# A change to a kernel

A Trainium2 kernel in raw Bass. Each change is traced through the code before it is run; then its result is given, and at the end why.

## The inputs

From the reference program:

~~~python
D_MODEL = 1024
BATCH = 1
SEQ = 512
DEPTH = 2
HEAD_DIM = 64
N_HEADS_A = 8
N_HEADS_B = 8
N_KV_HEADS_B = 2
DILATED_BRANCHES = ((128, 1), (512, 4), (2048, 16))
WINDOW_B = 128
REL_BUCKETS = 32
REL_MAX_DIST = 1024
N_REL_HEADS = N_HEADS_A + N_HEADS_B
D_ATTN_IN = (3 * N_HEADS_A + N_HEADS_B + 2 * N_KV_HEADS_B) * HEAD_DIM
D_ATTN_OUT = (N_HEADS_A + N_HEADS_B) * HEAD_DIM
RWKV_HEAD = 64
RWKV_HEADS = D_MODEL // RWKV_HEAD
DECAY_LORA = 64
AAA_LORA = 64
GATE_LORA = 128
D_FF = 4 * D_MODEL
N_ATTN_LAYERS = (DEPTH + 1) // 2
N_RWKV_LAYERS = DEPTH // 2
NORM_EPS = 1e-6
GN_EPS = 64e-5
NEG_INF = -1e30
F32 = jnp.float32
DEPTH_2 = 1
PLE_DIM = 256
S5_WIDTH = 512
S5_GROUP = 16
S5_GROUPS = S5_WIDTH // S5_GROUP
S5_STATE = 64
S5_DT_MIN = 1e-3
S5_DT_MAX = 1e-1
LRU_WIDTH = 1280
LRU_HEADS = 10
LRU_HEAD_DIM = LRU_WIDTH // LRU_HEADS
LRU_C = 8.0
CONV_WIDTH = 4
IN_COLS = 2 * S5_WIDTH + 2 * LRU_WIDTH + 2 * D_MODEL
_drawn_inputs = setup_inputs
def setup_inputs(seed=0):
    out = dict(first_inputs(seed))
    for name, value in second_inputs(seed + 1).items():
        if name != "x":
            out[name + "_2"] = value
    return out
def setup_inputs(seed=0):
    import zlib
    import numpy as np
    out = dict(_drawn_inputs(seed))
    spreads = {}
    factors = {'attn_sink': 8.0,
     'rk_gn_b': 4.613,
     'rk_w1': 5.709,
     'rk_w2': 6.013,
     's5_a_re_2': 64.0,
     's5_a_im_2': 37.576,
     's5_log_dt_2': 45.056,
     's5_b_re_2': 52.864,
     's5_b_im_2': 54.632,
     's5_c_re_2': 52.768,
     's5_c_im_2': 51.952,
     'conv_b_2': 5.697,
     'lru_b_a_2': 44.761,
     'lru_b_x_2': 8.0,
     'g_post_2': 2.849}
    for name, (base, spread) in spreads.items():
        noise = np.random.default_rng([zlib.crc32(name.encode()), seed]).standard_normal(out[name].shape)
        drawn = base * np.exp(spread * noise) if base else spread * noise
        out[name] = __import__('jax').numpy.asarray(drawn.astype(out[name].dtype))
    for name, factor in factors.items():
        out[name] = (out[name] * factor).astype(out[name].dtype)
    return out
~~~

## The kernel

This version passes the check below. Parts that the changes do not touch are left out, as marked.

~~~python
from contextlib import ExitStack
import numpy as np
import concourse.bass as bass
from concourse import mybir
P = 128
SEQ = 512
D = 1024
DT = D // P
FF = 4 * D
FT = FF // P
HEAD = 64
NORM_EPS = 1e-6
GN_EPS = 64e-5
NEG = -1e30
ARENA = 30800
# ... lines 16 to 19 left out
CH = 64
# ... lines 21 to 23 left out
ST = S5G * S5N // P
XT = S5W // P
LRUW = 1280
LT = LRUW // P
CONV = 4
# ... lines 29 to 37 left out
LPAD = SEQ + CONV - 1
# ... lines 39 to 43 left out
DENSE = [
# ... lines 45 to 49 left out
    ("w_in", 40, DT), ("w_in_end", 2 * XT + 2 * LT + 2 * DT - 40, DT), ("glu", 2 * XT, XT), ("w_bs", DT, XT),
    ("lru", 2 * LT, 1), ("w_bl", DT, LT), ("w_out", DT, DT), ("ple", DT, PLE // P), ("gate", DT, DT),
]
SPLIT = {"qk", "v", "attn_out", "w_in", "w_in_end", "up0a", "down0a", "up0b", "down0b", "up1a", "down1a", "up1b", "down1b"}
# ... lines 54 to 66 left out
FIRST_BLOCK, FIRST_TILE, LAST_TILE, SPLIT_COUNT = plan()
# ... lines 68 to 71 left out
for _name, _n in [("norm_g", 8 * DT), ("mu_prev", 6 * DT), ("mu_next", 6 * DT), ("k_k", DT), ("k_a", DT),
                  ("r_k", DT), ("gn_w", DT), ("gn_b", DT), ("w0", 2 * DT), ("a0", 2 * DT), ("g_pre", DT),
                  ("g_post", DT), ("a_re", ST), ("a_im", ST), ("log_dt", ST), ("s5_d", XT),
                  ("conv_w", CONV * LT), ("conv_b", LT), ("b_a", LT), ("b_x", LT), ("lam", LT),
# ... lines 76 to 87 left out
def constants():
# ... lines 89 to 98 left out
    row, col = np.arange(CH)[:, None], np.arange(CH)[None, :]
    def both(m):
        return np.concatenate([m, m], axis=0)
    def level(rows_first, l):
        w = 1 << l
        same = (row // (2 * w)) == (col // (2 * w))
        low, high = (row, col) if rows_first else (col, row)
        return same & (low // w % 2 == 0) & (high // w % 2 == 1)
    put("eye", both(np.eye(CH)))
    put("incl", np.concatenate([both(row <= col), both(row >= col)], axis=1))
    put("strict", np.concatenate([both(row < col), both(row > col)], axis=1))
# ... lines 110 to 127 left out
STOPS = {"attn": "up0a", "mlp": "lora_w", "rwkv": "up1a", "mlp1": "w_in"}
def program(nc, t, out, stop=None):
    ctx = ExitStack()
    with ctx:
# ... lines 132 to 134 left out
        def sem(name):
            if name not in sems:
                sems[name] = ctx.enter_context(nc.semaphore(name))
            return sems[name]
# ... lines 139 to 151 left out
        der = sb("der", 6 * DT + DT + 8 * ST + 2 * LT)
        s5c = sb("s5c", ST * 2 * 32)
# ... lines 154 to 168 left out
        def bank(b, width=SEQ):
            return ps[:, b * SEQ:b * SEQ + width]
        def tile(buf, i):
            return buf[:, bass.ts(i, SEQ)]
        def u_tile(i, shift=0):
            return u[:, bass.ds(i * PAD + 1 + shift, SEQ)]
        def u_lo_tile(i):
            return u_lo[:, bass.ds(i * PAD + 1, SEQ)]
        def col(name, i=0):
            return cols[:, bass.ds(COLS[name] + i, 1)]
        def const(name, i=0, width=P):
            return consts[:, CONSTS[name] + i * width:CONSTS[name] + (i + 1) * width]
        def square_tile(n, x):
            return u_tile(x) if n % 2 else sq[:, x % 2 * SEQ:(x % 2 + 1) * SEQ]
        def chunks(a):
            return a.rearrange("p (c s) -> p c s", c=NCH)
        def mask(name, i):
# ... lines 186 to 192 stand in the diff
        stage0 = top[0]
        qT = take(DT * SEQ)
        kT = take(5 * SEQ)
        vtok = take(4 * 640)
        attnT = take(DT * SEQ)
        bias = [take(SINK_W) for _ in range(4)]
        q_st = [take(SEQ) for _ in range(2)]
        k_st = take(SEQ)
        s_sb = [take(SEQ) for _ in range(2)]
        p_sb = [take(SEQ) for _ in range(2)]
        pt_sb = [take(SEQ) for _ in range(2)]
        o_tok = [take(P) for _ in range(2)]
        line_sb, line_const = attnT[0:16, 0:2 * SEQ], attnT[0:16, 2 * SEQ:4 * SEQ]
        rel_sb, onehot = attnT[0:32, 4 * SEQ:4 * SEQ + 16], attnT[0:32, 5 * SEQ:7 * SEQ]
        bias0 = stage0 + (DT + 5 + DT) * SEQ + 4 * 640
        attn_u_hi = take_rounded("attn_u_hi", DT * SEQ)
        attnT_lo = rounded("attnT_lo", arena, DT * SEQ, bias0 - DT * SEQ)
        attnT_hi = rounded("attnT_hi", arena, DT * SEQ, top[0] - DT * SEQ)
        s5_in = arena[:, bias0:bias0 + ST * 64]
        s5_t = [arena[:, bias0 + ST * (64 + 32 * n):bias0 + ST * (96 + 32 * n)] for n in range(2)]
        tmp0 = bias0 + ST * 128
# ... lines 214 to 246 left out
                for q in range(2):
                    prev, n, nxt = [lambda per, c=0, k=k: r * (2 * per) + (k * per + c) for k in (q, q + 1, q + 2)]
                    body(1 - q, n, prev, nxt)
            body((DT - 1) % 2, fixed(DT - 1), fixed(DT - 2), None)
        def pair_tile(buf, n):
            return buf[:, bass.ds(n(SEQ), SEQ)]
        def pair_col(name, n, d=0):
            return cols[:, bass.ds(n(1, COLS[name] + d * DT), 1)]
        top[0] = stage0
        in_u_hi = rounded("in_u_hi", arena, DT * SEQ)
        s5x = take(XT * SEQ)
        s5g = take(XT * SEQ)
        lrug = take(LT * SEQ)
        gs = take(DT * SEQ)
        gl = take(DT * SEQ)
        lrux = take(LT * LPAD)
        free0 = [take(SEQ) for _ in range((ARENA - top[0]) // SEQ)]
        sgt = free0[0:2]
# ... lines 265 to 271 stand in the diff
        def tmp(n):
            return arena[:, tmp0 + n * ST:tmp0 + (n + 1) * ST]
        y_ready, y_taken = sem("y_ready"), sem("y_taken")
        landed = [sem(f"weights_landed_{s}") for s in range(RING)]
        block = ctx.enter_context(nc.Block())
        @block.sync
        def _(sp):
            def stream(first, end):
                b = first
                while b < end:
                    step, m = None, 1
                    while b >= RING and b + RING * (m + 1) <= end:
                        now = [LAST_TILE[b + RING * m + j - RING] for j in range(RING)]
                        was = [LAST_TILE[b + RING * (m - 1) + j - RING] for j in range(RING)]
                        gaps = {x - y for x, y in zip(now, was)}
                        if len(gaps) != 1 or step not in (None, min(gaps)):
                            break
                        step, m = min(gaps), m + 1
                    if m >= 2:
                        with sp.Fori(0, m) as i:
                            for j in range(RING):
                                sp.wait_ge(y_ready, i * step + LAST_TILE[b + j - RING])
# ... lines 294 to 298 left out
                    else:
                        if b >= RING:
                            sp.wait_ge(y_ready, LAST_TILE[b - RING])
# ... lines 302 to 311 left out
            stream(0, FIRST_BLOCK["attn_out"] + RING)
# ... lines 313 to 325 left out
            if stop in ("attn", "mlp"):
                stream(FIRST_BLOCK["attn_out"] + RING, FIRST_BLOCK[STOPS[stop]])
                return
            stream(FIRST_BLOCK["attn_out"] + RING, FIRST_BLOCK["o"])
# ... lines 330 to 332 left out
            sp.wait_ge(y_ready, FIRST_TILE["r"])
# ... lines 334 to 338 left out
            if stop in ("rwkv", "mlp1"):
                stream(FIRST_BLOCK["o"], FIRST_BLOCK[STOPS[stop]])
                return
            stream(FIRST_BLOCK["o"], NBLOCKS)
        @block.tensor
        def _(pe):
            def dense(name, rhs, steps=1, rhs_ready=None, first=0, count=None):
                n, k = SHAPE[name]
                per = n // steps
                b0, t0 = FIRST_BLOCK[name], FIRST_TILE[name]
                def step(i):
                    for j in range(per):
                        if t0 + j >= 2:
                            pe.wait_ge(y_taken, i * per + (t0 + j - 1))
# ... lines 353 to 373 left out
                        mm.then_inc(y_ready, 1)
# ... lines 375 to 380 left out
            def mean_square(n):
                for x in range(DT):
                    pe.wait_ge(sem("sq_ready"), DT * n + x + 1)
                    if x == 0 and n:
                        pe.wait_ge(sem("rms_ready"), n)
# ... lines 386 to 398 left out
            t0, b0 = FIRST_TILE["v"], FIRST_BLOCK["qk"]
            for j in range(5):
                pe.wait_ge(y_taken, t0 + j - 1)
# ... lines 402 to 414 left out
                mm.then_inc(y_ready, 1)
            pe.wait_ge(y_taken, FIRST_TILE["attn_out"])
# ... lines 417 to 474 left out
            def mlp(n, first_norm):
                mean_square(first_norm)
                for half, part in enumerate("ab"):
                    dense(f"up{n}{part}", lambda x: (tile(mlp_u_hi, x), u_lo_tile(x)), steps=2,
                          rhs_ready=split_tile(n + 1))
                    dense(f"down{n}{part}", lambda x: (tile(mid_hi, x), tile(mid_lo, x)), steps=4, rhs_ready=lambda j, x: (
# ... lines 481 to 489 left out
            for x in range(DT):
                pe.wait_ge(sem("kk_squared"), x + 1)
                if x == 0:
                    pe.wait_ge(y_taken, FIRST_TILE["o"])
# ... lines 494 to 583 left out
                        each(B[d], R[d]["TT"], R[d]["X"]).then_inc(sem("dt_ready"), 1)
# ... lines 585 to 662 left out
            dense("w_in", lambda x: (tile(in_u_hi, x), u_lo_tile(x)), steps=5, rhs_ready=split_tile(3))
            dense("w_in_end", lambda x: (tile(in_u_hi, x), u_lo_tile(x)))
            pe.wait_ge(sem("s5b_landed"), 16)
            pe.wait_ge(y_taken, FIRST_TILE["glu"])
# ... lines 667 to 675 left out
            for j in range(ST):
                if j >= 2:
                    pe.wait_ge(sem("s5_in_taken"), 4 * (j - 1))
                for x in range(2):
                    nc.tensor.matmul(bank(2 + 2 * (j % 2) + x), s5b[:, (2 * j + x) * P:(2 * j + x + 1) * P],
                                     tile(s5x, j // 4), start=True, stop=True).then_inc(sem("s5_in"), 1)
                if j >= 1:
                    s5_out(j - 1)
            s5_out(ST - 1)
            dense("glu", lambda x: tile(s5x, x),
                  rhs_ready=lambda j, x: pe.wait_ge(sem("gelu_ready"), x + 1) if j == 0 else None)
            dense("w_bs", lambda x: tile(s5g, x),
                  rhs_ready=lambda j, x: pe.wait_ge(sem("s5_gated"), x + 1) if j == 0 else None)
            t0, b0 = FIRST_TILE["lru"], FIRST_BLOCK["lru"]
            for n in range(2 * LT):
                pe.wait_ge(y_taken, t0 + n - 1)
# ... lines 692 to 695 left out
                pe.wait_ge(sem("conv_ready"), n // 2 + 1)
                nc.tensor.matmul(bank((t0 + n) % 2), ring[:, at:at + P], conv[n // 2], start=True, stop=True
                                 ).then_inc(y_ready, 1)
# ... lines 699 to 708 left out
        def _(act):
# ... lines 710 to 721 left out
            def root_mean(n):
# ... lines 723 to 725 left out
                nc.scalar.activation(rstd[:, :], bank(7), ACT.Sqrt, bias=const("eps", 0, 1)).then_inc(sem("rms_ready"), 1)
# ... lines 727 to 734 left out
            def take_out(name, n, dst=wbuf, splits=False):
                for x in range(DT):
                    if splits and x + AHEAD < DT:
                        split_high(FIRST_BLOCK[name] + x + AHEAD)
                    act.wait_ge(y_ready, FIRST_TILE[name] + x + 1)
                    squares(n, x, bank((FIRST_TILE[name] + x) % 2))
                    nc.scalar.activation(tile(dst, x), bank((FIRST_TILE[name] + x) % 2), ACT.Copy).then_inc(y_taken, 1)
                root_mean(n)
            def take_tile(name, x, dst, func=ACT.Copy, **kw):
                act.wait_ge(y_ready, FIRST_TILE[name] + x + 1)
                nc.scalar.activation(dst, bank((FIRST_TILE[name] + x) % 2), func, **kw).then_inc(y_taken, 1)
            act.wait_ge(sem("cols_loaded"), 16)
            act.wait_ge(sem("consts_loaded"), 16)
            nc.scalar.activation(derived(DT_, ST), cols[:, COLS["log_dt"]:COLS["log_dt"] + ST], ACT.Exp
                                 ).then_inc(sem("dt_exp"), 1)
            act.wait_ge(sem("s5_angles"), 1)
            nc.scalar.activation(derived(MAG, ST), derived(X_, ST), ACT.Exp).then_inc(sem("s5_exp"), 1)
            nc.scalar.activation(tmp(0), derived(X_, ST), ACT.Tanh, scale=0.5).then_inc(sem("s5_exp"), 1)
            nc.scalar.activation(tmp(1), derived(TH_, ST), ACT.Sin).then_inc(sem("s5_exp"), 1)
            nc.scalar.activation(tmp(2), derived(TH_, ST), ACT.Sin, scale=0.5).then_inc(sem("s5_exp"), 1)
            act.wait_ge(sem("lam_abs"), 1)
            nc.scalar.activation(tmp(10)[:, 0:LT], tmp(9)[:, 0:LT], ACT.Exp, scale=-1.0).then_inc(sem("lam_exp"), 1)
# ... lines 757 to 762 left out
            for x in range(DT):
                split_high(x + AHEAD)
                take_tile("qk", x, tile(qT, x), scale=float(HEAD) ** -0.5)
# ... lines 766 to 771 left out
            with act.Fori(0, 4) as i:
                def exponent(n):
# ... lines 774 to 778 left out
                    nc.scalar.activation(p_sb[n % 2], s_sb[n % 2], ACT.Exp, bias=small[:, 4 + r:5 + r],
                                         accum_out=small[:, 8 + r:9 + r]).then_inc(sem("p_ready"), 1)
                    nc.scalar.activation(small[:, 12 + r:13 + r], col("sink", head), ACT.Exp,
                                         bias=small[:, 4 + r:5 + r]).then_inc(sem("sink_ready"), 1)
                def output(n):
# ... lines 784 to 788 left out
                    nc.scalar.activation(o_tok[m % 2][:, n % 2 * HEAD:(n % 2 + 1) * HEAD],
                                         bank(6 + n % 2, HEAD), ACT.Copy,
                                         scale=small[:, 16 + r:17 + r]).then_inc(sem("o_taken"), 1)
# ... lines 792 to 817 left out
            def mlp(n, first_norm):
                for b in range(AHEAD):
                    split_high(FIRST_BLOCK[f"up{n}a"] + b)
                pre_norm(first_norm)
                split_u_high(first_norm, mlp_u_hi)
                for half, part in enumerate("ab"):
                    t0, b0 = FIRST_TILE[f"up{n}{part}"], FIRST_BLOCK[f"up{n}{part}"]
                    with act.Fori(0, 2) as i:
                        for j in range(8):
                            split_high(b0 + j + AHEAD, i, 8)
                            act.wait_ge(y_ready, i * 8 + (t0 + j + 1))
                            nc.scalar.activation(relu[j % 2], bank((t0 + j) % 2), ACT.Relu).then_inc(sem("relu_ready"), 1)
                            act.wait_ge(y_taken, i * 8 + (t0 + j + 1))
                            at = bass.ds(i * (8 * SEQ) + j * SEQ, SEQ)
                            nc.scalar.activation(mid_hi[:, at], mid[:, at], ACT.Copy).then_inc(sem("mid_high"), 1)
                    t0, b0 = FIRST_TILE[f"down{n}{part}"], FIRST_BLOCK[f"down{n}{part}"]
                    for x in range(DT):
# ... lines 835 to 837 left out
                        if half == 0:
                            act.wait_ge(y_ready, t0 + x + 1)
                            nc.scalar.activation(tile(wbuf, x), bank((t0 + x) % 2), ACT.Copy).then_inc(y_taken, 1)
                        else:
                            act.wait_ge(y_taken, t0 + x + 1)
# ... lines 843 to 850 left out
            for m, c in enumerate([1, 4, 5, 0, 2, 3]):
                if m >= 2:
                    name = ["lora_w", "lora_a", "lora_g", "r"][m - 2]
                    act.wait_ge(y_ready, FIRST_TILE[name] + SHAPE[name][0])
                for x in range(DT):
# ... lines 856 to 858 left out
                    nc.scalar.activation(tile(mixb[m % 2], x), u_tile(x), ACT.Copy, scale=der[:, at:at + 1]
# ... lines 860 to 874 left out
            for x in range(DT):
                if x >= 2:
                    act.wait_ge(sem("kk_summed"), x - 1)
                nc.scalar.activation(sq[:, x % 2 * SEQ:(x % 2 + 1) * SEQ], tile(kTr, x), ACT.Square,
                                     scale=col("k_k", x)).then_inc(sem("kk_squared"), 1)
                if x >= 1:
                    act.wait_ge(sem("kk_clamped"), x)
                    nc.scalar.activation(tile(kk, x - 1), tile(kk, x - 1), ACT.Sqrt).then_inc(sem("kk_root"), 1)
            act.wait_ge(sem("kk_clamped"), DT)
            nc.scalar.activation(tile(kk, DT - 1), tile(kk, DT - 1), ACT.Sqrt).then_inc(sem("kk_root"), 1)
            def take_turned(dst, src, name):
                for c in range(2):
                    for e in range(2):
                        to = dst.rearrange("p (b c s) -> p b c s", c=2, s=CH)[e * HEAD:(e + 1) * HEAD, :, c, :]
                        of = src.rearrange("p (b e s) -> p b e s", e=2, s=CH)[c * CH:(c + 1) * CH, :, e, :]
                        ins = nc.scalar.activation(to, of, ACT.Copy)
                ins.then_inc(sem(name), 1)
            def features(n, F, step):
# ... lines 893 to 902 left out
                if step == 1:
                    for d in range(2):
                        act.wait_ge(sem("decay_summed"), n(2, d + 1))
                        nc.scalar.activation(F[d]["ka"], F[d]["ro"], ACT.Exp, scale=DECAY).then_inc(sem("decays_ready"), 1)
                        nc.scalar.activation(F[d]["al"], F[d]["al"], ACT.Exp, scale=-DECAY).then_inc(sem("decays_ready"), 1)
                        act.wait_ge(sem("decays_ready"), n(6, 3 * d + 1))
                        nc.scalar.activation(F[d]["ro"], F[d]["ro"], ACT.Exp, scale=-DECAY).then_inc(sem("decays_ready"), 1)
# ... lines 910 to 913 left out
            def out_deviations(n, F):
                for d in range(2):
                    act.wait_ge(sem("var_ready"), n(2, d + 1))
                    nc.scalar.activation(F[d]["ka"], bank(4 * d + 3), ACT.Sqrt, bias=const("eps", 1, 1)
# ... lines 918 to 969 left out
            for b in range(AHEAD):
                split_high(FIRST_BLOCK["w_in"] + b)
            pre_norm(8)
            split_u_high(8, in_u_hi)
            tiles = ([("s5x", x) for x in range(XT)] + [("s5g", x) for x in range(XT)]
                     + [("lrux", x) for x in range(LT)] + [("lrug", x) for x in range(LT)]
                     + [("gs", x) for x in range(DT)] + [("gl", x) for x in range(DT)])
            t0 = FIRST_TILE["w_in"]
            gated = []
            for n, (name, x) in enumerate(tiles):
                if n + AHEAD < len(tiles):
                    split_high(FIRST_BLOCK["w_in"] + n + AHEAD)
                act.wait_ge(y_ready, t0 + n + 1)
                src = bank((t0 + n) % 2)
                if name in ("s5g", "lrug"):
                    if len(gated) >= 2:
                        act.wait_ge(y_taken, t0 + gated[-2] + 1)
# ... lines 987 to 989 left out
                if n in (2 * XT, 2 * XT + 2 * LT):
                    act.wait_ge(y_taken, t0 + n)
                if name == "s5x":
                    nc.scalar.activation(tile(s5x, x), src, ACT.Copy).then_inc(y_taken, 1)
                elif name == "lrux":
                    nc.scalar.activation(lrux[:, x * LPAD + CONV - 1:(x + 1) * LPAD], src, ACT.Copy).then_inc(y_taken, 1)
                else:
                    nc.scalar.activation(tile(gs if name == "gs" else gl, x), src, ACT.Sigmoid).then_inc(y_taken, 1)
            act.dma_start(s5b, t["s5_b"]).then_inc(sem("s5b_landed"), 16)
            for j in range(ST):
                v = V[j % 2]
                act.wait_ge(sem("s5_phase"), j + 1)
                nc.scalar.activation(v["S"], v["A"], ACT.Sin, scale=TWO_PI).then_inc(sem("s5_sine"), 1)
                nc.scalar.activation(v["C"], v["A"], ACT.Sin, scale=TWO_PI / 2).then_inc(sem("s5_sine"), 1)
            for x in range(XT):
                act.wait_ge(sem("s5_skipped"), x + 1)
                nc.scalar.activation(tile(s5x, x), tile(s5x, x), ACT.Gelu_apprx_tanh).then_inc(sem("gelu_ready"), 1)
            act.wait_ge(sem("gelu_ready"), XT)
            t0 = FIRST_TILE["glu"]
            for x in range(XT):
                act.wait_ge(y_ready, t0 + 2 * x + 1)
                if x >= 2:
                    act.wait_ge(sem("s5_gated"), x - 1)
                nc.scalar.activation(sgt[x % 2], bank((t0 + 2 * x) % 2), ACT.Sigmoid).then_inc(sem("glu_sigmoid"), 1)
            t0 = FIRST_TILE["lru"]
            act.wait_ge(y_taken, t0)
            for x in range(LT):
                act.wait_ge(y_ready, t0 + 2 * x + 1)
                nc.scalar.activation(rate[x], bank((t0 + 2 * x) % 2), ACT.Sigmoid, bias=col("b_a", x)).then_inc(y_taken, 1)
                act.wait_ge(y_ready, t0 + 2 * x + 2)
                if x >= 2:
# ... lines 1021 to 1032 stand in the diff
            for x in range(DT):
                take_tile("ple", x, tile(gl, x))
            for x in range(DT):
                act.wait_ge(y_ready, FIRST_TILE["gate"] + x + 1)
                if x >= 2:
                    act.wait_ge(sem("gated"), x - 1)
                nc.scalar.activation(sgt[x % 2], bank((FIRST_TILE["gate"] + x) % 2), ACT.Sigmoid).then_inc(y_taken, 1)
            for x in range(DT):
                act.wait_ge(sem("final"), x + 1)
                act.dma_start(out[:, x * SEQ:(x + 1) * SEQ], tile(gl, x)).then_inc(sem("out_stored"), 16)
            act.wait_ge(sem("out_stored"), 16 * DT)
        @block.vector
        def _(dve):
            V_ = nc.vector
            steps = [0]
            def link(ins):
                steps[0] += 1
                ins.then_inc(sem("param_step"), 1)
                dve.wait_ge(sem("param_step"), steps[0])
            def normalise(n, g, x_of, out_of):
                dve.wait_ge(sem("rms_ready"), n + 1)
                V_.reciprocal(rstd[:, :], rstd[:, :]).then_inc(sem("rstd_ready"), 1)
                dve.wait_ge(sem("rstd_ready"), n + 1)
                for x in range(DT):
                    V_.scalar_tensor_tensor(out=out_of(x), in0=x_of(x), scalar=col(g[0], g[1] + x), in1=rstd[:, :],
# ... lines 1058 to 1068 left out
            for half in range(2):
                at = slice(half * SEQ, (half + 1) * SEQ)
                V_.tensor_tensor(line_sb[:, at], bank(5 + half)[0:16, :], line_const[:, at], ALU.add
# ... lines 1072 to 1076 left out
            TT, TS, STT = V_.tensor_tensor, V_.tensor_scalar, V_.scalar_tensor_tensor
            TT(derived(X_, ST), cs("a_re", ST), derived(DT_, ST), ALU.mult).then_inc(sem("param_x"), 1)
            link(TT(derived(TH_, ST), cs("a_im", ST), derived(DT_, ST), ALU.mult))
            th = derived(TH_, ST)
            link(TS(tmp(3), th, 1.0 / TWO_PI, ROUND, ALU.mult, ALU.add))
            link(TS(tmp(3), tmp(3), -ROUND, None, ALU.add))
            for part in TURN_PARTS:
                link(STT(out=th, in0=tmp(3), scalar=-part, in1=th, op0=ALU.mult, op1=ALU.add))
            dve.wait_ge(sem("param_x"), 1)
            TS(th, th, PI_BELOW, -PI_BELOW, ALU.min, ALU.max).then_inc(sem("s5_angles"), 1)
            dve.wait_ge(sem("s5_angles"), 1)
            link(TS(tmp(4), th, 1.0 / TWO_PI, None, ALU.mult))
            link(TS(tmp(5), tmp(4), ROUND12, None, ALU.add))
            link(TS(derived(PHH, ST), tmp(5), -ROUND12, None, ALU.add))
            link(TT(derived(PHL, ST), tmp(4), derived(PHH, ST), ALU.subtract))
            dve.wait_ge(sem("s5_exp"), 4)
            t_, sin_, sh_ = tmp(0), tmp(1), tmp(2)
            link(TS(tmp(3), t_, -1.0, 1.0, ALU.mult, ALU.add))
            link(V_.reciprocal(tmp(3), tmp(3)))
            link(STT(out=t_, in0=t_, scalar=2.0, in1=tmp(3), op0=ALU.mult, op1=ALU.mult))
            link(TT(sh_, sh_, sh_, ALU.mult))
            link(TS(tmp(3), sh_, -2.0, 1.0, ALU.mult, ALU.add))
            link(TT(tmp(3), tmp(3), t_, ALU.mult))
            link(STT(out=tmp(3), in0=sh_, scalar=-2.0, in1=tmp(3), op0=ALU.mult, op1=ALU.add))
            link(TT(tmp(4), derived(MAG, ST), sin_, ALU.mult))
            re, im = cs("a_re", ST), cs("a_im", ST)
# ... lines 1103 to 1105 left out
            link(V_.reciprocal(tmp(5), tmp(5)))
# ... lines 1107 to 1109 left out
            link(TT(derived(ZRE, ST), tmp(6), tmp(5), ALU.mult))
# ... lines 1111 to 1113 left out
            link(TT(derived(ZIM, ST), tmp(6), tmp(5), ALU.mult))
            dve.wait_ge(sem("s5_c_loaded"), 16)
            cin = s5_in.rearrange("p (j r n) -> p j r n", j=ST, r=2)
            cout = s5c[:, :].rearrange("p (j r n) -> p j r n", j=ST, r=2)
            ca, cb = [a.rearrange("p (j n) -> p j n", j=ST) for a in s5_t]
            zre = derived(ZRE, ST).unsqueeze(2).to_broadcast([P, ST, 32])
            zim = derived(ZIM, ST).unsqueeze(2).to_broadcast([P, ST, 32])
            link(TT(ca, cin[:, :, 0, :], zre, ALU.mult))
            link(TT(cb, cin[:, :, 1, :], zim, ALU.mult))
            link(TT(cout[:, :, 0, :], ca, cb, ALU.subtract))
            link(TT(ca, cin[:, :, 0, :], zim, ALU.mult))
            link(TT(cb, cin[:, :, 1, :], zre, ALU.mult))
            link(TT(ca, ca, cb, ALU.add))
            link(TS(cout[:, :, 1, :], ca, -1.0, None, ALU.mult))
            lam, y, z, z2, acc = cs("lam", LT), tmp(10)[:, 0:LT], tmp(11)[:, 0:LT], tmp(12)[:, 0:LT], tmp(13)[:, 0:LT]
            STT(out=tmp(9)[:, 0:LT], in0=lam, scalar=-1.0, in1=lam, op0=ALU.mult, op1=ALU.max).then_inc(sem("lam_abs"), 1)
            dve.wait_ge(sem("lam_exp"), 1)
            link(TS(z, y, 2.0, None, ALU.add))
            link(V_.reciprocal(z, z))
            link(TT(z, z, y, ALU.mult))
            link(TT(z2, z, z, ALU.mult))
            link(TS(acc, z2, 1.0 / 17, 1.0 / 15, ALU.mult, ALU.add))
            for n in (13, 11, 9, 7, 5, 3, 1):
                link(TT(acc, acc, z2, ALU.mult))
                link(TS(acc, acc, 1.0 / n, None, ALU.add))
            link(TT(acc, acc, z, ALU.mult))
# ... lines 1140 to 1145 stand in the diff
            link(TS(der[:, OMKA:OMKA + DT], cs("k_a", DT), -1.0, 1.0, ALU.mult, ALU.add))
            V_.tensor_copy(small[:, 40:41], der[:, OMKA:OMKA + 1]).then_inc(sem("s5c_ready"), 1)
            pre_norm(0, ("norm_g", 0))
            split_u_low(0, attn_u_hi)
            with dve.Fori(0, 4) as i:
                def biased(n):
                    half, qi, e = n // 8, n % 8 // 2, n % 2
                    head = (2 * i + e) if n < 8 else (i + 8 + 4 * e)
                    r = n % 4
                    dve.wait_ge(sem("s_ready"), i * 16 + (n + 1))
                    if n % 8 < 2:
                        dve.wait_ge(sem(f"bias_landed_{2 * half + e}"), i * 16 + 16)
                    if n >= 2:
                        dve.wait_ge(sem("p_ready"), i * 16 + (n - 1))
                    dve.nop(nofuse=True)
                    V_.tensor_tensor_reduce(s_sb[n % 2], bank(2 + n % 2), bias[2 * half + e][:, (3 - qi) * P:(3 - qi) * P + SEQ],
                                            1.0, -3.0e38, ALU.add, ALU.max, small[:, r:r + 1]).then_inc(sem("s_biased"), 1)
                    dve.wait_ge(sem("s_biased"), i * 16 + (n + 1))
                    TS(small[:, 4 + r:5 + r], small[:, r:r + 1], col("sink", head), -1.0, ALU.max, ALU.mult
                       ).then_inc(sem("max_ready"), 1)
                def denominator(n):
# ... lines 1167 to 1171 left out
                    V_.reciprocal(small[:, 16 + r:17 + r], small[:, 20 + r:21 + r]).then_inc(sem("rden_ready"), 1)
                def turned(n):
# ... lines 1174 to 1176 left out
                    V_.tensor_copy(pt_sb[n % 2], bank(4 + n % 2)).then_inc(sem("pt_taken"), 1)
# ... lines 1178 to 1190 left out
            def mlp(n, first_norm, g):
                pre_norm(first_norm, ("norm_g", g * DT))
                split_u_low(n + 1, mlp_u_hi)
                for half, part in enumerate("ab"):
                    t0, done = FIRST_TILE[f"up{n}{part}"], n * FT + half * FT // 2
                    with dve.Fori(0, 2) as i:
                        for j in range(8):
                            at = bass.ds(i * (8 * SEQ) + j * SEQ, SEQ)
                            dve.wait_ge(sem("relu_ready"), i * 8 + (done + j + 1))
                            TT(mid[:, at], bank((t0 + j) % 2), relu[j % 2], ALU.mult).then_inc(y_taken, 1)
                            dve.wait_ge(sem("mid_high"), i * 8 + (done + j + 1))
                            TT(mid_lo[:, at], mid[:, at], mid_hi[:, at].bitcast(F32), ALU.subtract).then_inc(sem("mid_split"), 1)
                t0 = FIRST_TILE[f"down{n}b"]
                for x in range(DT):
                    dve.wait_ge(y_ready, t0 + x + 1)
                    TT(tile(wbuf, x), tile(wbuf, x), bank((t0 + x) % 2), ALU.add).then_inc(y_taken, 1)
# ... lines 1207 to 1213 left out
            for m, c in enumerate([1, 4, 5, 0, 2, 3]):
                for x in range(DT):
                    dve.wait_ge(sem("mix_started"), m * DT + x + 1)
                    STT(out=tile(mixb[m % 2], x), in0=u_tile(x, -1), scalar=col("mu_prev", c * DT + x),
                        in1=tile(mixb[m % 2], x), op0=ALU.mult, op1=ALU.add).then_inc(sem("mix_half"), 1)
                for x in range(DT):
                    dve.wait_ge(sem("mix_half"), m * DT + x + 1)
                    STT(out=tile(mixb[m % 2], x), in0=u_tile(x, 1), scalar=col("mu_next", c * DT + x),
                        in1=tile(mixb[m % 2], x), op0=ALU.mult, op1=ALU.add).then_inc(sem("mixed"), 1)
            for x in range(DT):
                dve.wait_ge(sem("kk_summed"), x + 1)
                TS(tile(kk, x), bank(6 + x % 2), 1e-24, None, ALU.max).then_inc(sem("kk_clamped"), 1)
            for x in range(DT):
                dve.wait_ge(sem("kk_root"), x + 1)
                V_.reciprocal(tile(kk, x), tile(kk, x)).then_inc(sem("kk_inverse"), 1)
            for x in range(DT):
                dve.wait_ge(sem("kk_inverse"), x + 1)
                STT(out=tile(kk, x), in0=tile(kTr, x), scalar=col("k_k", x), in1=tile(kk, x),
# ... lines 1232 to 1235 left out
            def features(n, F, ends_at, step):
                if step == 0:
                    for d in range(2):
# ... lines 1239 to 1241 left out
                        V_.tensor_tensor_scan(dst, const("carry", 0, SEQ), src, 0.0, ALU.mult, ALU.add
# ... lines 1243 to 1248 left out
                for d in range(2):
                    r = F[d]
                    dve.wait_ge(sem("z_taken"), n(6, 3 + d))
                    TS(r["kd"], r["be"], pair_col("k_a", n), der[:, bass.ds(n(1, OMKA), 1)], ALU.mult, ALU.add
                       ).then_inc(sem("kd_factor"), 1)
                for d in range(2):
                    r = F[d]
                    dve.wait_ge(sem("decays_ready"), n(6, 3 * (d + 1)))
                    V_.tensor_copy(ends_at[d], ends(r["ro"], d)).then_inc(sem("p_end_ready"), 1)
                    STT(out=r["al"], in0=r["al"], scalar=-1.0, in1=pair_tile(kk, n), op0=ALU.mult, op1=ALU.mult
# ... lines 1259 to 1269 left out
            def out_scaled(n, F):
                for d in range(2):
                    dve.wait_ge(sem("deviation"), n(2, d + 1))
                    V_.reciprocal(F[d]["ka"], F[d]["ka"]).then_inc(sem("deviation_inverse"), 1)
# ... lines 1274 to 1276 left out
                for d in range(2):
                    dve.wait_ge(sem("o_scaled"), n(2, d + 1))
                    dve.wait_ge(sem("bonus_done"), n(2, d + 1))
                    STT(out=F[d]["al"], in0=F[d]["al"], scalar=pair_col("gn_w", n), in1=F[d]["ro"], op0=ALU.mult, op1=ALU.add
                        ).then_inc(sem("with_bonus"), 1)
                for d in range(2):
                    dve.wait_ge(sem("with_bonus"), n(2, d + 1))
                    STT(out=F[d]["al"], in0=F[d]["al"], scalar=pair_col("gn_b", n), in1=F[d]["g"], op0=ALU.add, op1=ALU.mult
# ... lines 1285 to 1287 left out
            def pair(parity, n, prev, nxt):
# ... lines 1289 to 1293 left out
                for d in range(2):
                    r = F[d]
                    dve.wait_ge(sem("features_p"), n(2, d + 1))
                    STT(out=r["kd"], in0=r["kd"], scalar=pair_col("r_k", n), in1=pair_tile(rT, n), op0=ALU.mult, op1=ALU.mult
# ... lines 1298 to 1317 left out
                for j in range(NCH):
                    for d in range(2):
                        dve.wait_ge(sem("u_ready"), n(16, 2 * j + d + 1))
                        V_.tensor_copy(st_u[d], bank(4 * d + 1, CH)).then_inc(sem("u_taken"), 1)
                    if j == NCH - 1:
                        break
                    for d in range(2):
# ... lines 1325 to 1329 left out
                        if j == 0:
                            TS(new, bank(4 * d + 2, CH), decay, None, ALU.mult).then_inc(sem("state_ready"), 1)
                        else:
                            dve.wait_ge(sem("state_decayed"), n(12, k - 1))
                            STT(out=new, in0=bank(4 * d + 2, CH), scalar=decay, in1=st_p[d],
                                op0=ALU.mult, op1=ALU.add).then_inc(sem("state_ready"), 1)
                    if j < NCH - 2:
                        for d in range(2):
# ... lines 1338 to 1340 left out
                            dve.wait_ge(sem("state_ready"), n(14, k + 1))
                            TS(st_p[d], st_s[d][(j + 1) % 2], p_end[parity][d][:, nxt_c:nxt_c + 1], None, ALU.mult
                               ).then_inc(sem("state_decayed"), 1)
            first, last = (lambda per, c=0: c), (lambda per, c=0: (DT - 1) * per + c)
            for step in range(2):
                features(first, feats[0], p_end[0], step)
            over_pairs(dve, pair)
            out_centered(last, feats[(DT - 1) % 2])
            out_bonus(last, feats[(DT - 1) % 2])
            out_scaled(last, feats[(DT - 1) % 2])
            post_norm(5, ("norm_g", 5 * DT), kTr)
            if stop == "rwkv":
                return
            mlp(1, 6, 6)
            if stop == "mlp1":
                return
            pre_norm(8, ("g_pre", 0))
# ... lines 1358 to 1364 stand in the diff
                    dve.wait_ge(y_taken, t0 + n)
                TT(dst, bank((t0 + n) % 2), sgt[gates % 2], ALU.mult).then_inc(y_taken, 1)
                gates += 1
            def phase(j):
                v = V[j % 2]
                a, b = v["A"], v["B"]
                if j >= 2:
                    dve.wait_ge(sem("s5_turned"), 2 * (j - 1))
                else:
                    dve.wait_ge(y_taken, FIRST_TILE["glu"])
                iota = const("iota", 0, SEQ)
                link(TS(a, iota, der[:, PHH + j:PHH + j + 1], None, ALU.mult))
                link(TS(b, a, ROUND, -ROUND, ALU.add, ALU.add))
                link(TT(a, a, b, ALU.subtract))
                link(STT(out=a, in0=iota, scalar=der[:, PHL + j:PHL + j + 1], in1=a, op0=ALU.mult, op1=ALU.add))
                link(TS(b, a, ROUND, -ROUND, ALU.add, ALU.add))
                TT(a, a, b, ALU.subtract).then_inc(sem("s5_phase"), 1)
            phase(0)
            for j in range(ST):
                v = V[j % 2]
                if j + 1 < ST:
# ... lines 1386 to 1388 left out
                link(TS(v["C"], v["C"], -2.0, 1.0, ALU.mult, ALU.add))
# ... lines 1390 to 1395 left out
                mag = der[:, MAG + j:MAG + j + 1].to_broadcast([P, SEQ])
                dve.wait_ge(sem("s5_back"), 2 * j + 1)
                V_.tensor_tensor_scan(v["A"], mag, v["v1"], 0.0, ALU.mult, ALU.add).then_inc(sem("s5_scanned"), 1)
                dve.wait_ge(sem("s5_back"), 2 * j + 2)
                V_.tensor_tensor_scan(v["B"], mag, v["v3"], 0.0, ALU.mult, ALU.add).then_inc(sem("s5_scanned"), 1)
                if j + 1 < ST:
                    phase(j + 1)
                if j % 4 == 3:
                    m = j // 4
                    dve.wait_ge(sem("s5_out"), j + 1)
                    STT(out=tile(s5x, m), in0=tile(s5x, m), scalar=col("s5_d", m), in1=bank(6 + m % 2),
                        op0=ALU.mult, op1=ALU.add).then_inc(sem("s5_skipped"), 1)
            t0 = FIRST_TILE["glu"]
            for x in range(XT):
                dve.wait_ge(y_ready, t0 + 2 * x + 2)
                dve.wait_ge(sem("glu_sigmoid"), x + 1)
                TT(sgt[x % 2], bank((t0 + 2 * x + 1) % 2), sgt[x % 2], ALU.mult).then_inc(y_taken, 2)
                dve.wait_ge(y_taken, t0 + 2 * x + 2)
                TT(tile(s5g, x), tile(s5g, x), sgt[x % 2], ALU.mult).then_inc(sem("s5_gated"), 1)
            t0 = FIRST_TILE["w_bs"]
# ... lines 1416 to 1442 stand in the diff
                link(V_.tensor_tensor_scan(rate[x], a, b, 0.0, ALU.mult, ALU.add))
                TT(tile(lrug, x), tile(lrug, x), rate[x], ALU.mult).then_inc(sem("lru_gated"), 1)
            t0 = FIRST_TILE["w_bl"]
            for x in range(DT):
                dve.wait_ge(y_ready, t0 + x + 1)
                TT(tile(gl, x), tile(gl, x), bank((t0 + x) % 2), ALU.mult).then_inc(y_taken, 1)
            post_norm(9, ("g_post", 0))
            t0 = FIRST_TILE["gate"]
            for x in range(DT):
                dve.wait_ge(y_taken, t0 + x + 1)
                TT(tile(gl, x), tile(gl, x), sgt[x % 2], ALU.mult).then_inc(sem("gated"), 1)
        @block.gpsimd
        def _(pool):
            G = nc.gpsimd
            up = u[:, :].rearrange("p (t n) -> p t n", t=DT)
            G.memset(up[:, :, 0:1], 0.0).then_inc(sem("pads_zeroed"), 1)
            G.memset(up[:, :, PAD - 1:PAD], 0.0).then_inc(sem("pads_zeroed"), 1)
# ... lines 1460 to 1465 left out
            def split_stream(first, end):
                assert (end - first) % RING == 0
                with pool.Fori(0, (end - first) // RING) as i:
                    for j in range(RING):
                        split_low(first + j, i, RING)
# ... lines 1471 to 1474 left out
            for b in range(FIRST_BLOCK["attn_out"] + AHEAD):
                split_low(b)
            with pool.Fori(0, 4) as i:
                pool.wait_ge(y_taken, FIRST_TILE["attn_out"])
# ... lines 1479 to 1483 left out
            for b in range(FIRST_BLOCK["attn_out"] + AHEAD, FIRST_BLOCK["up0a"]):
# ... lines 1485 to 1488 left out
            split_stream(FIRST_BLOCK["up0a"], FIRST_BLOCK["lora_w"])
# ... lines 1490 to 1492 left out
            pool.wait_ge(y_taken, FIRST_TILE["o"])
# ... lines 1494 to 1523 left out
                    G.tensor_tensor(chunks(R[d]["TT"]), chunks(R[d]["L"]), mask("level", d * LEVELS), ALU.mult
                                    ).then_inc(sem("tt_masked"), 1)
                for d in range(2):
                    pool.wait_ge(sem("tt_masked"), n(2, d + 1))
                    G.tensor_tensor(chunks(R[d]["TT"]), chunks(R[d]["TT"]), eye, ALU.add).then_inc(sem("tt_started"), 1)
                if nxt:
                    pool.wait_ge(sem("scores_ready"), n(15, 15))
                    pool.nop(nofuse=True)
                    stage_v(nxt)
                for l in range(2, LEVELS):
                    for d in range(2):
                        pool.wait_ge(sem("x_ready"), n(10, 2 * (l - 2) + d + 1))
                        level_mask(l, d)
                    if nxt and l >= 4:
                        features(nxt, feats[1 - parity], l - 4)
            first = lambda per, c=0: c
            stage_v(first)
            for step in range(2):
                features(first, feats[0], step)
            over_pairs(pool, pair)
            add_out(5, kTr)
            if stop == "rwkv":
                return
            split_stream(FIRST_BLOCK["up1a"], FIRST_BLOCK["w_in"])
            add_out(7)
            if stop == "mlp1":
                return
            split_stream(FIRST_BLOCK["w_in"], FIRST_BLOCK["glu"])
            pool.wait_ge(sem("rms_ready"), 9)
            pool.wait_ge(y_ready, FIRST_TILE["w_in"])
            G.memset(lrux.rearrange("p (t n) -> p t n", t=LT)[:, :, 0:CONV - 1], 0.0).then_inc(sem("conv_zeroed"), 1)
            for j in range(ST):
                v = V[j % 2]
                pool.wait_ge(sem("s5_in_taken"), 4 * j + 2)
                G.tensor_tensor(v["v1"], v["v1"], v["v2"], ALU.add).then_inc(sem("s5_back"), 1)
                pool.wait_ge(sem("s5_in_taken"), 4 * j + 4)
                G.tensor_tensor(v["v3"], v["v3"], v["v4"], ALU.subtract).then_inc(sem("s5_back"), 1)
                pool.wait_ge(sem("s5_scanned"), 2 * (j + 1))
                G.tensor_tensor(v["v1"], v["A"], v["C"], ALU.mult).then_inc(sem("s5_part"), 1)
                G.tensor_tensor(v["v2"], v["B"], v["S"], ALU.mult).then_inc(sem("s5_part"), 1)
                G.tensor_tensor(v["v3"], v["B"], v["C"], ALU.mult).then_inc(sem("s5_part"), 1)
                G.tensor_tensor(v["v4"], v["A"], v["S"], ALU.mult).then_inc(sem("s5_part"), 1)
                pool.wait_ge(sem("s5_part"), 4 * j + 2)
                G.tensor_tensor(v["v1"], v["v1"], v["v2"], ALU.subtract).then_inc(sem("s5_turned"), 1)
                pool.wait_ge(sem("s5_part"), 4 * j + 4)
                G.tensor_tensor(v["v3"], v["v3"], v["v4"], ALU.add).then_inc(sem("s5_turned"), 1)
            for x in range(LT):
                pool.wait_ge(y_taken, FIRST_TILE["lru"] + 2 * x + 2)
                G.tensor_tensor(conv[x], conv[x], i_t[x % 2], ALU.mult).then_inc(sem("lru_in"), 1)
            for x in range(DT):
                pool.wait_ge(y_taken, FIRST_TILE["w_bl"] + x + 1)
                G.tensor_tensor(tile(gs, x), tile(gs, x), tile(gl, x), ALU.add).then_inc(sem("merged"), 1)
# ... lines 1576 to 1586 left out
def lay_out(**inputs):
# ... lines 1588 to 1596 left out
    glu = a["w_glu_2"][0]
    glu = np.concatenate([glu[:, o + x * P:o + (x + 1) * P] for x in range(XT) for o in (S5W, 0)], axis=1)
    lru = np.stack([w[0, n] for n in range(LT) for w in (a["lru_w_a_2"], a["lru_w_x_2"])])[:, None]
    w_in = units(a["w_in_2"][0])
    parts = {"qk": units(qk), "v": units(v), "attn_out": units(wo),
             "lora_w": units(both(a["rk_w1"])), "lora_a": units(both(a["rk_a1"])), "lora_g": units(both(a["rk_g1"])),
             "r": units(a["rk_w_r"][0]), "k": units(a["rk_w_k"][0]), "rv": units(a["rk_w_v"][0]), "o": units(a["rk_w_o"][0]),
             "w_in": w_in[0:40], "w_in_end": w_in[40:], "glu": units(glu), "w_bs": units(a["w_bs_2"][0]), "lru": lru,
# ... lines 1605 to 1607 left out
    for n in range(2):
        for part, at in (("a", slice(0, half)), ("b", slice(half, FF))):
            parts[f"up{n}{part}"], parts[f"down{n}{part}"] = units(a["mlp_w1"][n][:, at]), units(a["mlp_w2"][n][at])
    wall = zeros((NBLOCKS, P, UPB, P), np.float32)
    for name, n, k in DENSE:
        w = parts[name].reshape(n * k, P, P)
        for x in range(0, n * k, UPB):
            some = w[x:x + UPB]
            wall[FIRST_BLOCK[name] + x // UPB][:, 0:len(some)] = some.transpose(1, 0, 2)
# ... lines 1617 to 1624 left out
    fields = {"norm_g": a["norm_g"], "mu_prev": a["rk_mu_prev"], "mu_next": a["rk_mu_next"], "k_k": a["rk_k_k"],
# ... lines 1626 to 1628 left out
              "conv_w": a["conv_w_2"], "conv_b": a["conv_b_2"], "b_a": a["lru_b_a_2"], "b_x": a["lru_b_x_2"],
# ... lines 1630 to 1635 left out
    s5_b = zeros((P, ST, 2, P), np.float32)
    s5_c = zeros((P, ST, 2, 32), np.float32)
# ... lines 1638 to 1656 left out
~~~

## The check

Each version is built for the chip and then run in the instruction-level simulator with its race detector on. The run must end, and the outputs must be finite and agree with the reference within bounds. A version can fail by a data race, a semaphore race, a deadlock, NaN or inf, wrong values, a read of memory that it has not written, or a refusal by the build. The simulator fills memory that was never written with NaN and refuses most reads of bytes that still belong to an earlier tile.

## Change 1, to the kernel above

~~~diff
--- before.py
+++ after.py
@@ -186,7 +186,7 @@
             return const(name, i, CH).unsqueeze(1).to_broadcast([P, NCH, CH])
         MU0, OMKA, DT_, X_, TH_, MAG, PHH, PHL, ZRE, ZIM = [
             0, 48, 56, 56 + ST, 56 + 2 * ST, 56 + 3 * ST, 56 + 4 * ST, 56 + 5 * ST, 56 + 6 * ST, 56 + 7 * ST]
-        SP4 = 56 + 8 * ST
+        SP4, SP8 = 56 + 8 * ST, 56 + 8 * ST + LT
         def derived(at, n=1):
             return der[:, at:at + n]
         wbuf = take(DT * SEQ)
@@ -265,7 +265,9 @@
         s5b = u[:, 0:2 * ST * P]
         free1 = [tile(wbuf, n) for n in range(DT)] + free0
         V = [dict(zip(["A", "B", "S", "C", "v1", "v2", "v3", "v4"], free1[8 * n:])) for n in range(2)]
-        conv = [u[:, n * SEQ:(n + 1) * SEQ] for n in range(DT)] + [tile(s5x, n) for n in range(2)]
+        conv = [lrux[:, x * LPAD + CONV - 1:(x + 1) * LPAD] for x in range(LT)]
+        conv_sum = free0[2:4]
+        lru_a = [u[:, n * SEQ:(n + 1) * SEQ] for n in range(DT)] + [tile(s5x, n) for n in range(2)]
         rate = [tile(wbuf, n) for n in range(DT)] + [tile(s5x, n) for n in range(2, 4)]
         i_t, root, fa, fb = free0[0:2], free0[2:4], free0[4:6], free0[6:8]
         pT = s5g[:, 0:2 * SEQ]
@@ -1021,12 +1023,14 @@
                     act.wait_ge(sem("lru_in"), x - 1)
                 nc.scalar.activation(i_t[x % 2], bank((t0 + 2 * x + 1) % 2), ACT.Sigmoid, bias=col("b_x", x)).then_inc(y_taken, 1)
                 act.wait_ge(y_taken, t0 + 2 * x + 1)
+                nc.scalar.activation(lru_a[x], rate[x], ACT.Exp, scale=der[:, SP8 + x:SP8 + x + 1]).then_inc(sem("a_ready"), 1)
+                act.wait_ge(sem("a_ready"), x + 1)
                 nc.scalar.activation(rate[x], rate[x], ACT.Tanh, scale=der[:, SP4 + x:SP4 + x + 1]).then_inc(sem("tanh_ready"), 1)
             for x in range(LT):
                 act.wait_ge(sem("tanh_ready"), x + 1)
                 if x >= 2:
                     act.wait_ge(sem("lru_b"), x - 1)
-                nc.scalar.activation(root[x % 2], rate[x], ACT.Sqrt, scale=4.0).then_inc(sem("root_ready"), 1)
+                nc.scalar.activation(root[x % 2], rate[x], ACT.Sqrt).then_inc(sem("root_ready"), 1)
             act.wait_ge(y_ready, FIRST_TILE["lru"])
             act.dma_start(pT, t["p"]).then_inc(sem("p_loaded"), 16)
             take_out("w_out", 9)
@@ -1140,6 +1144,7 @@
             link(TS(z2, lam, -1.0, 0.0, ALU.mult, ALU.max))
             link(STT(out=z2, in0=acc, scalar=2.0, in1=z2, op0=ALU.mult, op1=ALU.add))
             link(TS(der[:, SP4:SP4 + LT], z2, 4.0, None, ALU.mult))
+            link(TS(der[:, SP8:SP8 + LT], z2, -8.0, None, ALU.mult))
             mu0 = der[:, MU0:MU0 + 6 * DT]
             link(TT(mu0, cs("mu_prev", 6 * DT), cs("mu_next", 6 * DT), ALU.add))
             TS(mu0, mu0, -1.0, 1.0, ALU.mult, ALU.add).then_inc(sem("mu_ready"), 1)
@@ -1358,7 +1363,24 @@
             split_u_low(3, in_u_hi)
             t0 = FIRST_TILE["w_in"]
             gates = 0
+            def convolve(x):
+                def tap(n):
+                    return lrux[:, x * LPAD + n:x * LPAD + n + SEQ]
+                part = conv_sum[x % 2]
+                dve.wait_ge(y_taken, t0 + 2 * XT + x + 1)
+                link(TS(part, tap(0), col("conv_w", x), col("conv_b", x), ALU.mult, ALU.add))
+                for n in range(1, CONV):
+                    ins = STT(out=part if n < CONV - 1 else conv[x], in0=tap(n), scalar=col("conv_w", n * LT + x),
+                              in1=part, op0=ALU.mult, op1=ALU.add)
+                    if n < CONV - 1:
+                        link(ins)
+                    else:
+                        ins.then_inc(sem("conv_ready"), 1)
+            dve.wait_ge(sem("conv_zeroed"), 1)
             for n in list(range(XT, 2 * XT)) + list(range(2 * XT + LT, 2 * XT + 2 * LT)):
+                if n == 2 * XT + LT:
+                    for x in range(LT):
+                        convolve(x)
                 dst = tile(s5g, n - XT) if n < 2 * XT else tile(lrug, n - 2 * XT - LT)
                 dve.wait_ge(sem("silu_sigmoid"), gates + 1)
                 if n in (XT, 2 * XT + LT):
@@ -1416,27 +1438,10 @@
             for x in range(DT):
                 dve.wait_ge(y_ready, t0 + x + 1)
                 TT(tile(gs, x), tile(gs, x), bank((t0 + x) % 2), ALU.mult).then_inc(y_taken, 1)
-            dve.wait_ge(sem("conv_zeroed"), 1)
-            dve.wait_ge(y_ready, FIRST_TILE["w_bs"])
             for x in range(LT):
-                def tap(n):
-                    return lrux[:, x * LPAD + n:x * LPAD + n + SEQ]
-                link(TS(conv[x], tap(0), col("conv_w", x), col("conv_b", x), ALU.mult, ALU.add))
-                for n in range(1, CONV):
-                    ins = STT(out=conv[x], in0=tap(n), scalar=col("conv_w", n * LT + x), in1=conv[x], op0=ALU.mult, op1=ALU.add)
-                    if n < CONV - 1:
-                        link(ins)
-                    else:
-                        ins.then_inc(sem("conv_ready"), 1)
-            for x in range(LT):
-                dve.wait_ge(sem("tanh_ready"), x + 1)
-                a, b = fa[x % 2], fb[x % 2]
-                link(TS(b, rate[x], 1.0, None, ALU.add))
-                link(V_.reciprocal(b, b))
-                link(TS(a, rate[x], -1.0, 1.0, ALU.mult, ALU.add))
-                link(TT(a, a, b, ALU.mult))
+                a, b = lru_a[x], fb[x % 2]
                 dve.wait_ge(sem("root_ready"), x + 1)
-                link(TT(b, b, root[x % 2], ALU.mult))
+                link(STT(out=b, in0=a, scalar=1.0, in1=root[x % 2], op0=ALU.add, op1=ALU.mult))
                 dve.wait_ge(sem("lru_in"), x + 1)
                 TT(b, b, conv[x], ALU.mult).then_inc(sem("lru_b"), 1)
                 dve.wait_ge(sem("lru_b"), x + 1)
~~~

### Trace

1. The hunks in order.
- Constants: adds `SP8 = 56 + 8 * ST + LT`, an offset into `der`.
- Buffers: `conv[x]` now aliases `lrux[:, x*LPAD+3:(x+1)*LPAD]`; `conv_sum = free0[2:4]`; `lru_a` takes the old `conv` bytes (`u` tiles 0..7, `s5x` tiles 0, 1).
- ScalarE LRU loop: a new Exp writes `lru_a[x]` from `rate[x]`, increments the new `a_ready` and waits on it. The Sqrt loses `scale=4.0`.
- VectorE set-up: writes `der[:, SP8:SP8+LT] = -8 * z2`.
- VectorE: the convolution moves into the `w_in` gate loop, with `conv_zeroed` and `y_taken` waits.
- VectorE LRU loop: the old convolution, the `y_ready` wait on `w_bs`, the `tanh_ready` wait and four instructions go; `b = (a + 1) * root`.

2. Does `der` hold SP8? Its width is `6 * DT + DT + 8 * ST + 2 * LT` = 56 + 8·ST + 20. SP8 + LT = 56 + 8·ST + 20, an exact fit. The write is linked and comes in the set-up, where `SP4` is written, before `pre_norm(0)` and many ordered stages ahead of the read. Its operand `z2` was linked two lines earlier. In bounds and written.

3. Is the new arithmetic equal to the old? Let s = r·softplus(−lam), with `z2` = softplus(−lam). Old: t = tanh(4s), a = (1−t)/(1+t) = exp(−8s), b = 2√t/(1+t) = √(1−a²). New: a = exp(−8s) directly. Since t = (1−a)/(1+a), (1+a)·√t = √((1−a)(1+a)) = √(1−a²). The formulas agree. z2 ≥ 0 and r is a sigmoid, so the Exp argument is at most 0 and the Sqrt argument at least 0: nothing non-finite. On the chip the Trainium skill, ScalarE: Activation LUTs, gives exp errors up to 165 ULP as measured; this touches a near 1, a small relative effect.

4. The in-place last tap. LPAD = 515. `tap(3)` = `lrux[:, x*515+3 : x*515+515]`, and `conv[x]` is the same range, so `out` and `in0` coincide exactly. x = 0: 3..515; x = 5: 2578..3090; x = 9: 4638..5150. Taps 0..2 overlap it partly, but they are read by earlier instructions, each closed by `link`. Both tensor inputs are SBUF from partition 0. The pads at columns 0..2 are covered by `dve.wait_ge(sem("conv_zeroed"), 1)`; GpSimd posts that after `split_stream` and `y_ready >= FIRST_TILE["w_in"]`. `split_low` is left out; TensorE needs those splits for the `w_in` tiles.

5. Can the early `conv_zeroed` wait hang? VectorE waits before its first gate, n = XT = 4 (rate uses `s5x` tiles 0..3). GpSimd reaches the memset only after `split_stream(FIRST_BLOCK["w_in"], FIRST_BLOCK["glu"])`, which splits every block of `w_in` and `w_in_end`: 2·4 + 2·10 + 2·8 = 44 tiles with k = DT = 8. GpSimd's queue runs that loop first. To split block b it needs b to have landed. The sync queue issues block b only after `sp.wait_ge(y_ready, LAST_TILE[b - RING])`, so the ring slot must be consumed by TensorE first.

6. Following it with numbers. TensorE runs tile j after `pe.wait_ge(y_taken, i * per + (t0 + j - 1))`, so tile j needs tiles up to j−2 taken. ScalarE increments `y_taken` for tiles 0..3 (`s5x`). For tiles 4..7 (`s5g`) the increment comes from VectorE: `TT(dst, bank((t0 + n) % 2), sgt[gates % 2], ALU.mult).then_inc(y_taken, 1)`. With VectorE held at `conv_zeroed`, `y_taken` stays at t0 + 4. Tile 4 needs t0+3, tile 5 needs t0+4: both run. Tile 6 needs t0+5 and stops. ScalarE cannot add more: lines 987 to 989 are left out, but at n = 6 it waits `y_taken >= t0 + gated[-2] + 1` = t0+5 and `y_ready >= t0+7`. So `y_ready` stops at t0 + 6.

7. How far does the weight stream get? ScalarE calls `split_high(FIRST_BLOCK["w_in"] + n + AHEAD)` per tile n, so there is one block per tile, 44 blocks. With `y_ready` at t0+6, blocks 0..5 are consumed (`LAST_TILE` counted as the consumed value, or one more otherwise), so the sync queue can issue up to about block 5 + RING. The last block, 43, is issued only if RING is about 38 or more. A block is 8 units of 128 fp32 columns, 4 KiB per partition. The arena alone is 30800·4 = 123,200 bytes; `u`, `u_lo`, `h`-sized buffers are about 16 KiB each. A ring of 38 would be 152 KiB, 155,648 bytes; together 278,848, beyond the 224 KiB (229,376 bytes) per partition that the Trainium skill, SBUF — State Buffer, gives. Also `assert (end - first) % RING == 0` with 44 blocks allows RING of 1, 2, 4, 11, 22 or 44, and with the 128 blocks from `up1a` to `w_in` (16+8·2 blocks per half at least, 64 in all) only powers of two: RING is at most 4.

8. Correction to the count in step 7: the MLP range is 64 blocks (per half 16 up, 8 down tiles of k = 16), not 128; the common divisors of 44 and 64 are 1, 2, 4, so the bound holds. The body of `split_low` is left out, but its work is the split of a block held in a ring slot; block 43 cannot be split before it arrives, and the printed sync waits hold it back. The cycle: VectorE waits `conv_zeroed`; GpSimd's memset sits behind the split of block 43; block 43 waits `y_ready` near t0+40; TensorE tile 6 waits `y_taken >= t0+5`; that increment is VectorE's, behind the wait. In the old code the wait stood after `w_bs`, past all of this. Every schedule ends here.

9. Remaining places, never reached. `conv_sum` = `free0[2:4]` is shared with `root` and the S5 buffers `V`; `conv_sum[x % 2]` reuse two trips apart has links between. `convolve(x)` waits `y_taken >= t0 + 8 + x + 1`, the increment of the `lrux` copy: x = 0 at t0+9, x = 9 at t0+18. `lru_a[x]` is written after `act.wait_ge(y_taken, t0)` of `lru`, past the `w_bs` matmuls and the readers of `s5b` and `s5x`. The Tanh overwrite of `rate[x]` waits `a_ready`. VectorE reads `lru_a[x]` after `root_ready >= x+1`, which follows `a_ready` and `tanh_ready` on ScalarE. GpSimd's `conv[x]` update follows the matmuls that waited `conv_ready`.

10. Before the hang, no new access runs except the `der` write of step 2. The arithmetic, bounds and later orderings close; the one fault is the cycle of step 8, certain on every schedule and met in the `w_in` stage. The version is expected to hang there.

Verdict before the run: it deadlocks (chance of passing: 4 in 100).

### Result

The version deadlocked.

~~~text
DeadlockException: Deadlock detected!
simulate(): machine quiescent with 6 timeline(s) still parked — deadlock:
  Core 0: PE waits for ACT, ACT waits for PE.
  The program has branches, so an instruction said to be still to come may never run.
  Core 0: PE is stuck at I-8688 (EventSemaphore, just before kernel.py:370): y_taken (Sem101) is 162 and must be >= 163. ACT I-12112 (Activation, kernel.py:997) would add 1, but comes 7 instructions after I-12101, where ACT is stuck; 103 more instructions would add to it.
  Core 0: ACT is stuck at I-12101 (EventSemaphore, just before kernel.py:989): y_ready (Sem100) is 164 and must be >= 165. PE I-8542 (Matmult, kernel.py:372) adds 1 on each pass of its loop, and PE is stuck in that loop at I-8688; 79 more instructions would add to it.
  Core 0: PL is stuck at I-16467 (TensorTensor, kernel.py:1469): weights_high (Sem199) is 163 and must be >= 164. ACT I-12104 (Activation, kernel.py:719) would add 1, but comes 2 instructions after I-12101, where ACT is stuck; 34 more instructions would add to it.
  Core 0: SP is stuck at I-16833 (FusedRegOps, just before kernel.py:297): y_ready (Sem100) is 164 and must be >= 165. PE I-8542 (Matmult, kernel.py:372) adds 1 on each pass of its loop, and PE is stuck in that loop at I-8688; 79 more instructions would add to it.
  Core 0: DVE is stuck at I-15223 (EventSemaphore, just before kernel.py:1388): conv_zeroed (Sem242) is 0 and must be >= 1. PL I-16480 (Memset, kernel.py:1559) would add 1, but comes 8 instructions after I-16467, where PL is stuck.
~~~

## Trying a fix

Step 8 found this cycle. With w_in starting at tile 158, y_taken 162 is its t0+4 and y_ready 164 its t0+6. The fault is DVE waiting for conv_zeroed at 0, its memset behind PL's stalled split_stream; the memset must precede that stream.

~~~diff
--- before.py
+++ after.py
@@ -1554,8 +1554,8 @@
             if stop == "mlp1":
                 return
-            split_stream(FIRST_BLOCK["w_in"], FIRST_BLOCK["glu"])
             pool.wait_ge(sem("rms_ready"), 9)
             pool.wait_ge(y_ready, FIRST_TILE["w_in"])
             G.memset(lrux.rearrange("p (t n) -> p t n", t=LT)[:, :, 0:CONV - 1], 0.0).then_inc(sem("conv_zeroed"), 1)
+            split_stream(FIRST_BLOCK["w_in"], FIRST_BLOCK["glu"])
             for j in range(ST):
                 v = V[j % 2]
~~~

Both memset waits refer to work before the w_in matmuls, so they should need no w_in low split, and VectorE gets conv_zeroed before its gates. The moved wait could close a new cycle if the left-out norm or split_high code needs a w_in low split, which is unlikely. Reuse of the MLP bytes keeps both explicit guards. Hidden arena overlaps and the exp accuracy remain the smaller risks. Chance of passing: 86 in 100.

The patched version passed the check.

The run confirms that the reordered memset breaks the cycle and that no second fault shows; the patched version was not run on a chip. It cures the fault and keeps the change. It adds an order: the `w_in` low splits now stand behind the waits for `rms_ready >= 9` and `y_ready >= FIRST_TILE["w_in"]`. "the memset must precede that stream" is too strong: another engine could clear the pads. The forecast's overlap remarks guessed at left-out lines.

## Why change 1 failed

A wait must not precede, in its queue, an increment without which the producer cannot reach the post that is waited for. The rule comes from the code: GpSimd posts `conv_zeroed` behind a stream that advances only with `y_taken`, part of which VectorE posts in the gate loop. Before the change the wait stood after the `w_bs` multiplications, when all `w_in` tiles were long taken.

The cycle is in explicit semaphore waits, so a chip would hang too (not run); the Trainium skill, Debugging Trainium Hangs, lists unsatisfiable waits as a cause.

The trace in hindsight. The trace's verdict was right. Step 6 decided it: its stopping points for TensorE and ScalarE are the ones that the message reports.

Step 7 is false in "128 blocks"; the count is 64, as step 8 corrected. Step 5 is false in its aside that `rate` uses `s5x` tiles 0..3: `rate` takes tiles 2 and 3 only, and the first gate is n = 4 because `w_in` tiles 0..3 fill `s5x`. The verdict does not rest on the aside.

Steps 7 and 8 rested on left-out lines (RING, `split_low`) and guessed that GpSimd waits for a block to land. The message shows it waiting on `weights_high`, which the stalled ScalarE posts. The bound on RING was therefore not needed.

The trace named no second fault. The patched version keeps the code of steps 2, 3, 4 and 9 and passed, so the run found no fault there.

To carry over. When a wait is added to an engine's queue or moves earlier in it, list every wait that stands before the matching increment in the producer's queue, and check that none depends, directly or through other engines, on an increment that the waiting engine issues only after that wait. Here the producer first ran a streaming loop that advances only as `y_taken` advances.
